# A change to a kernel

A Trainium2 kernel in Tile. Each change is traced through the code before it is run; then its result is given, and at the end why.

## The reference

~~~python
import jax, jax.numpy as jnp
from jax import lax
import numpy as np
D_MODEL = 1024
BATCH = 1
SEQ = 1024
DEPTH = 1
GRID_W = 64
CTX_LEN = 256
D_MIX = D_MODEL
D_ATTN = D_MIX // 2
D_CONV = D_MIX - D_ATTN
HEAD_DIM = 64
N_HEADS = D_ATTN // HEAD_DIM
WIN_H = 8
WIN_W = 16
CONV_K = 3
ROPE_THETA = 10000.0
RMS_EPS = 1e-6
SPLIT_POINTS = (D_ATTN, 2 * D_ATTN, 3 * D_ATTN, 4 * D_ATTN,
                4 * D_ATTN + D_CONV, 4 * D_ATTN + 2 * D_CONV, 4 * D_ATTN + 3 * D_CONV)
D_IN = 4 * D_ATTN + 4 * D_CONV
kernel_name = "hybrid_natten_shortconv_dit_block"
def rmsnorm(x, g):
    xf = x.astype(jnp.float32)
    y = xf * lax.rsqrt(jnp.mean(xf * xf, axis=-1, keepdims=True) + RMS_EPS)
    return (y * g.astype(jnp.float32)).astype(x.dtype)
def adaln(cond, w_ada, b_ada):
    m = jax.nn.silu(cond) @ w_ada + b_ada
    return jnp.split(m, 3, axis=-1)
def heads(t):
    return t.reshape(*t.shape[:-1], N_HEADS, HEAD_DIM)
def axial_rope(t, n_cols):
    S = t.shape[1]
    nf = HEAD_DIM // 4
    inv = ROPE_THETA ** (-jnp.arange(nf, dtype=jnp.float32) / nf)
    pos = jnp.arange(S, dtype=jnp.int32)
    row = (pos // n_cols).astype(jnp.float32)
    col = (pos % n_cols).astype(jnp.float32)
    ang = jnp.stack([row[:, None] * inv, col[:, None] * inv], axis=1)
    cos = jnp.cos(ang)[:, None, :, None, :]
    sin = jnp.sin(ang)[:, None, :, None, :]
    tf = t.astype(jnp.float32).reshape(*t.shape[:-1], 2, 2, nf)
    rot = jnp.stack([-tf[..., 1, :], tf[..., 0, :]], axis=-2)
    return (tf * cos + rot * sin).reshape(t.shape).astype(t.dtype)
def neighbourhood_attention(q, k, v, kc, vc, rpb):
    Bn, S, H, Dh = q.shape
    rows = S // GRID_W
    wh = min(WIN_H, rows)
    scale = Dh ** -0.5
    q_plain = q.reshape(Bn, rows, GRID_W, H, Dh)
    q_rot = axial_rope(q, GRID_W).reshape(Bn, rows, GRID_W, H, Dh)
    k_rot = axial_rope(k, GRID_W).reshape(Bn, rows, GRID_W, H, Dh)
    v_g = v.reshape(Bn, rows, GRID_W, H, Dh)
    qi = jnp.arange(rows)
    row_start = jnp.clip(qi - wh // 2, 0, rows - wh)
    row_idx = row_start[:, None] + jnp.arange(wh)[None, :]
    k_rows = k_rot[:, row_idx]
    v_rows = v_g[:, row_idx]
    cols = jnp.arange(GRID_W)
    col_start = jnp.clip(cols - WIN_W // 2, 0, GRID_W - WIN_W)
    col_valid = (cols[None, :] >= col_start[:, None]) & (cols[None, :] < col_start[:, None] + WIN_W)
    dr = row_idx - qi[:, None] + (WIN_H - 1)
    dc = jnp.clip(cols[None, :] - cols[:, None] + (WIN_W - 1), 0, 2 * WIN_W - 2)
    bias = rpb[:, dr[:, None, :, None], dc[None, :, None, :]].astype(jnp.float32)
    s_lat = jnp.einsum('biqhd,birkhd->bhiqrk', q_rot, k_rows,
                       preferred_element_type=jnp.float32) * scale + bias
    s_lat = jnp.where(col_valid[:, None, :], s_lat, -jnp.inf)
    s_ctx = jnp.einsum('biqhd,blhd->bhiql', q_plain, kc,
                       preferred_element_type=jnp.float32) * scale
    n_lat = wh * GRID_W
    s = jnp.concatenate([s_lat.reshape(*s_lat.shape[:4], n_lat), s_ctx], axis=-1)
    p = jax.nn.softmax(s, axis=-1).astype(v.dtype)
    p_lat = p[..., :n_lat].reshape(s_lat.shape)
    p_ctx = p[..., n_lat:]
    o = (jnp.einsum('bhiqrk,birkhd->biqhd', p_lat, v_rows)
         + jnp.einsum('bhiql,blhd->biqhd', p_ctx, vc))
    return o.reshape(Bn, S, H * Dh)
def context_attention(qc, kc, vc):
    Bn, L, H, Dh = qc.shape
    s = jnp.einsum('blhd,bmhd->bhlm', qc, kc, preferred_element_type=jnp.float32) * (Dh ** -0.5)
    p = jax.nn.softmax(s, axis=-1).astype(vc.dtype)
    return jnp.einsum('bhlm,bmhd->blhd', p, vc).reshape(Bn, L, H * Dh)
def centred_short_conv(u, w, b):
    L = u.shape[1]
    pad = CONV_K // 2
    up = jnp.pad(u, ((0, 0), (pad, pad), (0, 0)))
    y = b
    for i in range(CONV_K):
        y = y + up[:, i:i + L] * w[i]
    return y
def gated_short_conv(u, bg, cg, zc, conv_w, conv_b):
    return bg * centred_short_conv(cg * u, conv_w, conv_b) * jax.nn.silu(zc)
def hybrid_layer(x, ctx, c, c_ctx, w_ada, b_ada, norm_g, w_in, q_norm_g, k_norm_g,
                 rpb, conv_w, conv_b, w_out, update_ctx):
    shift, scale, gate = adaln(c, w_ada, b_ada)
    shift_c, scale_c, gate_c = adaln(c_ctx, w_ada, b_ada)
    h = rmsnorm(x, norm_g) * (1 + scale[:, None]) + shift[:, None]
    hc = rmsnorm(ctx, norm_g) * (1 + scale_c) + shift_c
    q, k, v, za, u, bg, cg, zc = jnp.split(h @ w_in, SPLIT_POINTS, axis=-1)
    q = rmsnorm(heads(q), q_norm_g)
    k = rmsnorm(heads(k), k_norm_g)
    if update_ctx:
        qc, kc, vc, zac, uc, bgc, cgc, zcc = jnp.split(hc @ w_in, SPLIT_POINTS, axis=-1)
    else:
        kc, vc = jnp.split(hc @ w_in[:, D_ATTN:3 * D_ATTN], 2, axis=-1)
    kc = rmsnorm(heads(kc), k_norm_g)
    vc = heads(vc)
    attn = neighbourhood_attention(q, k, heads(v), kc, vc, rpb) * jax.nn.silu(za)
    conv = gated_short_conv(u, bg, cg, zc, conv_w, conv_b)
    x_new = x + gate[:, None] * (jnp.concatenate([attn, conv], axis=-1) @ w_out)
    if update_ctx:
        qc = rmsnorm(heads(qc), q_norm_g)
        attn_c = context_attention(qc, kc, vc) * jax.nn.silu(zac)
        conv_c = gated_short_conv(uc, bgc, cgc, zcc, conv_w, conv_b)
        ctx_new = ctx + gate_c * (jnp.concatenate([attn_c, conv_c], axis=-1) @ w_out)
    else:
        ctx_new = ctx
    return x_new, ctx_new
def setup_inputs(seed: int = 0) -> dict:
    key = jax.random.key(seed)
    ks = jax.random.split(key, 14)
    f32 = jnp.float32
    x = jax.random.normal(ks[0], (BATCH, SEQ, D_MODEL), f32)
    c = jax.random.normal(ks[1], (BATCH, D_MODEL), f32)
    ctx = jax.random.normal(ks[2], (BATCH, CTX_LEN, D_MODEL), f32)
    c_ctx = jax.random.normal(ks[3], (D_MODEL,), f32)
    w_ada = jax.random.normal(ks[4], (DEPTH, D_MODEL, 3 * D_MODEL), f32) * (0.5 * D_MODEL ** -0.5)
    b_ada = jax.random.normal(ks[5], (DEPTH, 3 * D_MODEL), f32) * 0.01
    norm_g = 1.0 + 0.1 * jax.random.normal(ks[6], (DEPTH, D_MODEL), f32)
    w_in = jax.random.normal(ks[7], (DEPTH, D_MODEL, D_IN), f32) * D_MODEL ** -0.5
    q_norm_g = 1.0 + 0.1 * jax.random.normal(ks[8], (DEPTH, HEAD_DIM), f32)
    k_norm_g = 1.0 + 0.1 * jax.random.normal(ks[9], (DEPTH, HEAD_DIM), f32)
    rpb = 0.1 * jax.random.normal(ks[10], (DEPTH, N_HEADS, 2 * WIN_H - 1, 2 * WIN_W - 1), f32)
    conv_w = jax.random.normal(ks[11], (DEPTH, CONV_K, D_CONV), f32) * CONV_K ** -0.5
    conv_b = 0.01 * jax.random.normal(ks[12], (DEPTH, D_CONV), f32)
    w_out = jax.random.normal(ks[13], (DEPTH, D_MIX, D_MODEL), f32) * D_MIX ** -0.5
    return {"x": x, "c": c, "ctx": ctx, "c_ctx": c_ctx, "w_ada": w_ada, "b_ada": b_ada,
            "norm_g": norm_g, "w_in": w_in, "q_norm_g": q_norm_g, "k_norm_g": k_norm_g,
            "rpb": rpb, "conv_w": conv_w, "conv_b": conv_b, "w_out": w_out}
def reference(x, c, ctx, c_ctx, w_ada, b_ada, norm_g, w_in, q_norm_g, k_norm_g,
              rpb, conv_w, conv_b, w_out):
    for l in range(DEPTH):
        x, ctx = hybrid_layer(x, ctx, c, c_ctx, w_ada[l], b_ada[l], norm_g[l], w_in[l],
                              q_norm_g[l], k_norm_g[l], rpb[l], conv_w[l], conv_b[l], w_out[l],
                              update_ctx=(l < DEPTH - 1))
    return x
_drawn_inputs = setup_inputs
def setup_inputs(seed=0):
    import zlib
    import numpy as np
    out = dict(_drawn_inputs(seed))
    spreads = {}
    factors = {'ctx': 6.223,
     'b_ada': 7.052,
     'q_norm_g': 8.0,
     'k_norm_g': 8.0,
     'rpb': 50.423,
     'conv_b': 36.693}
    for name, (base, spread) in spreads.items():
        noise = np.random.default_rng([zlib.crc32(name.encode()), seed]).standard_normal(out[name].shape)
        drawn = base * np.exp(spread * noise) if base else spread * noise
        out[name] = __import__('jax').numpy.asarray(drawn.astype(out[name].dtype))
    for name, factor in factors.items():
        out[name] = (out[name] * factor).astype(out[name].dtype)
    return out
~~~

## The kernel

This version passes the check below. Parts that the changes do not touch are left out, as marked.

~~~python
from contextlib import ExitStack
import numpy as np
import concourse.bacc as bacc
import concourse.bass as bass
import concourse.tile as tile
from concourse import mybir
from concourse.bass_utils import run_bass_kernel_spmd
F32 = mybir.dt.float32
F32R = mybir.dt.float32r
BF16 = mybir.dt.bfloat16
AF = mybir.ActivationFunctionType
ALU = mybir.AluOpType
# ... lines 13 to 15 left out
P = 128
D = 1024
T = 1024
L = 256
KT = D // P
GW, GH = 64, 16
NB = 8
NH, HD = 8, 64
NPAIR = NH // 2
NEG = -1.0e30
CTXT = 3
K_HALVES = [4, 5, 6, 0], [1, 2, 3, 7]
TICKS = [2, 3, 3, 4, 4, 4, 4, 1] + [4, 4, 4, 1] + [4, 4, 4, 2] + [4, 4, 4, 1] + 3 * [4, 4, 3, 1] + [3, 2, 3, 1]
# ... lines 29 to 37 stand in the diff
    "row5 sel5 fc041 ab5 u05 fc140 u15 fc042 hi05 fc141 hi15 lo05 pr6 ch6 lo15 sq8 cl6 q3 fc142 fc050 row6",
    "sq9 sel6 fc051 ab6 u06 fc150 root2 u16 fc052 hi06 fc151 hi16 lo06 pr7 lo16 fc152 ch7 row7 cl7 q4 fc060",
    "sel7 rg0 fc061 qh0 ab7 fc160 qh1 ql0 q5 fc062 qh2 u07 qh3 fc161 u17 hi07 Rt2 ql1 q6 fc162 hi17 lo07",
    "fc070 qh4 lo17 qh5 fc170 qh6 ql2 q7 e0 e1 e2 e3 fc071 qh7 ql3 fc171 R2 ql4 fc072 conv0 ql5 ql6 fc172",
# ... lines 42 to 44 left out
CQ, CK, CV, CZA, CU, CBG, CCG, CZC = (512 * i for i in range(8))
def body(tc, es, x, xb, xt, cb_, ct, w_mod, w_gate, b_ada, w_grp, w_col, q_g, k_g, bias, w_out, vecs, cst, out):
    nc = tc.nc
    strict = []
    class ordered:
        def __init__(self, engine):
            self.engine, self.last = engine, None
        def __getattr__(self, name):
            emit = getattr(self.engine, name)
            if self not in strict or name == "dma_start" and self is not sp:
                return emit
            def chained(*a, **kw):
                i = emit(*a, **kw)
                if self.last:
# ... lines 59 to 63 left out
    sp = ordered(nc.sync)
# ... lines 65 to 69 left out
    def mm3(ps, ah, al, bh, bl, first, last):
        i = pe.matmul(ps, ah, bh, start=first, stop=False)
        pe.matmul(ps, ah, bl, start=False, stop=False)
        pe.matmul(ps, al, bh, start=False, stop=last)
# ... lines 74 to 78 left out
    dr = es.enter_context(tc.tile_pool(name="dr", bufs=1, space=DRAM))
    def many(name, n, shape):
        return [dr.tile(shape, F32, name=f"{name}{i}")[:] for i in range(n)]
    o_d = many("o_d", NPAIR, [P, T])
    y_d = many("y_d", KT, [P, T])
    g_d = dr.tile([1, D], F32, name="g_d")
    rope_d = dr.tile([P, 2048], F32, name="rope_d")
    rs_d = many("rs_d", NPAIR, [2, 2, 512])
    z_d = many("z_d", NPAIR, [P, T])
    q_d = many("q_d", NPAIR, [P, 2, 4, 2, 256])
    k_d = many("k_d", NPAIR, [P, 4, 2, 256])
# ... lines 90 to 96 stand in the diff
    vec = cp.tile([P, P], F32, name="vec")
    nvec = vecs.shape[0]
# ... lines 99 to 105 stand in the diff
    oner = cp.tile([P, 64], F32R, name="oner")
    act.copy(oner[:, 0:1], few[:, 4:5])
    ones = oner[:, 0:1]
    vecT = es.enter_context(sbuf("vp", side="right")).tile([P, nvec], F32, name="vecT")
    def fill_up(pool_, n):
        pool_.tile([P, n // 4], F32, name="pad")
    c2 = cp.tile([P, KT, 2], F32, name="c2")
    ab = cp.tile([P, KT, 4], F32, name="ab")
    ng, bsh, bsc = vecT[:, 16:24], vecT[:, 24:32], vecT[:, 32:40]
    cw = vecT[:, 40:52]
    cb = vecT[:, 52:56]
    hs = ExitStack()
    hpool = hs.enter_context(sbuf("hpool", side="right"))
# ... lines 119 to 121 left out
    def more_h(ks):
        for k in ks:
            t = place(k, [P, 2, T], F32R, f"h{k}")
            hh.append(t[:, 0])
            hl.append(t[:, 1])
    cvp = hs.enter_context(sbuf("cvp", side="right"))
    bp = hs.enter_context(sbuf("bp", side="right"))
    b1 = bp.tile([P, KT], F32, name="b1")
    fill_up(bp, 192)
    hcs = es.enter_context(ExitStack())
    hcp = hcs.enter_context(sbuf("hcp"))
    hc = []
    def chunk_load(col, k):
        raw = wpp.tile([P, 3, P], F32, name="wr", tag="wr", bufs=5)
        sp.dma_start(raw[:].rearrange("p a n -> p (a n)"), w_grp[NPAIR if col == CU else (col - CQ) // P, k])
        return raw
    def chunk_split(raw):
        raw = raw[:].rearrange("p a b -> p (a b)")
# ... lines 140 to 165 left out
    def normed(qn, ps, scale, n):
        for h in range(n):
            cols = slice(h * HD, (h + 1) * HD)
            act.activation(qn[:, cols], ps[:, cols], AF.Identity, scale=scale[:, h:h + 1])
    stores = []
    def spill(dst, src):
        stores.append(lambda: sp.dma_start(dst, src.bitcast(F32)))
# ... lines 173 to 205 left out
    def ctx_products(ch):
        acc = [psm.tile([P, 512], F32, name="cacc", tag="U", bufs=2) for _ in range(2)]
        for k in range(KT):
            wh, _, both_ = ch[k]
# ... lines 210 to 220 left out
    def normed_ctx(pp, acc, scales):
        two, vs = [], next_vs()
# ... lines 223 to 239 left out
    def proj_tile(ch, t):
        ps = bank("pacc", "OOSS"[t % 4])
# ... lines 242 to 246 left out
        raws = []
# ... lines 248 to 269 left out
        for queue in chores:
# ... lines 271 to 288 left out
    def unit(col):
# ... lines 290 to 295 left out
        for half in range(2):
            cols = slice(half * 512, (half + 1) * 512)
            for k in range(KT):
                if k % 2 == 0:
                    yield None
                if k == 0:
# ... lines 302 to 304 left out
                    ps = psm.tile([P, 512], F32, name="pu", tag="U", bufs=2)
                if k % 2 == 0:
                    tick = 4 * half + k // 2
                    if nxt and tick == 0:
                        raws = unit_load(nxt)
# ... lines 310 to 313 left out
    def blocked(v):
        return v.rearrange("p (b r c) -> p b r c", b=2, r=16)
# ... lines 316 to 321 left out
    def conv_group(i, done=None):
# ... lines 323 to 329 left out
        def multiplied(half, ps):
            def product():
                dve.tensor_tensor(natural(cu[:, 1:T + 1], half), blocked(ps[:]), blocked(ub[half][:]), ALU.mult)
# ... lines 333 to 353 left out
        def taps(half, n):
            def middle():
                cvs.append(cvp.tile([P, 512], F32, name="cv", tag="cv", bufs=2))
# ... lines 357 to 370 left out
        def gains():
            for half, ps in sorted(done[CBG].items()) if done else ():
                chore(None, lambda half=half, ps=ps: times(half, ps, False), slow)
            for got in unit(CBG + i * P) if not done else ():
                if got:
                    half, ps = got
# ... lines 377 to 380 left out
        def gates():
            z, zs = [], []
# ... lines 383 to 390 left out
            for half in range(2):
                chore(None, lambda half=half: times(half, zs[half][:], done), slow)
            yield "stage"
        for part in (gains, gates) if done else (gates, gains):
            yield from part()
    held = []
    def silus(z):
        out = []
        for half, ps in z:
            out.append(cvp.tile([P, 512], F32, name="zs", tag="ub", bufs=2))
            act.activation(out[half], ps, AF.Silu)
        while held:
            for v in held.pop():
                act.activation(v, v, AF.Silu)
        return out
    def attn_group(f):
        def keep(half, ps):
            z = cvp.tile([P, 512], F32, name="z", tag="ub", bufs=2)
            act.copy(z, ps)
            sp.dma_start(z_d[f][:, half * 512:(half + 1) * 512], z)
        for got in unit(z_col(f)):
            if got:
# ... lines 413 to 420 stand in the diff
        pool.dma_start(ri_d[p].rearrange("h (x c) -> (h x) c", c=16), ri)
    def load_sums(f, half, rb, queue):
# ... lines 423 to 429 stand in the diff
    cxp = wps.enter_context(sbuf("cxp"))
    xs = ExitStack()
    xp = xs.enter_context(sbuf("xp"))
    sl = xs.enter_context(sbuf("sl", side="right"))
    pst = ExitStack()
    ps0 = pst.enter_context(psum("ps0"))
# ... lines 436 to 439 left out
    def load_x(t):
        if t < 4:
            if t % 2 == 0:
                pair.append(place(6 + t // 2, [P, 2, D], F32, "xn"))
            xn[t] = pair[t // 2][:, t % 2]
        else:
            xn[t] = xp.tile([P, D], F32, name="xn", tag="xn", bufs=4)[:]
        sp.dma_start(xn[t], xb[t * P:(t + 1) * P] if t < NB else cb_[(t - NB) * P:(t - NB + 1) * P])
# ... lines 448 to 456 left out
    acc0 = [{}, {}, {}]
    for u, half in (0, 0), (2, 0), (0, 1), (2, 1), (1, 0), (1, 1):
        acc0[u][half] = ps0.tile([P, 512], F32, name=f"acc{u}{half}", tag=f"acc{u}{half}")
# ... lines 460 to 474 left out
    def products(k):
        mods[k] = tr()
        for kt in range(KT):
            g = 32 * (kt % 4)
            pe.matmul(mods[k][g:g + 32, :2 * P], c32[:, kt], slabs[k][:, kt], start=kt < 4, stop=kt >= 4, skip_group_check=True)
    def row_copy(k):
        rows[k] = cvp.tile([P, 2 * P], F32, name="rw", tag="ub", bufs=2)
        act.copy(rows[k], mods[k][:, :2 * P])
# ... lines 483 to 485 left out
    def modulation(k):
        a = ab[:, k].rearrange("p (w j) -> p j w", w=2)
        dve.tensor_scalar(a[:, 1], mods[k][:, 2:4], b1[:, k:k + 1], ng[:, k:k + 1], ALU.add, ALU.mult)
        dve.tensor_scalar(a[:, 0], mods[k][:, 0:2], bsh[:, k:k + 1], None, ALU.add)
    scaled = {}
    def scale(key, src, r, k, w):
        odd = key[1] if w else key[0]
        hw = bmp.tile([P, 3 * 384 if odd % 2 else 512], F32, name="hw", tag=("kc_s", "bt")[odd % 2], bufs=2)
        scaled[key] = hw[:, :src.shape[1]]
# ... lines 495 to 502 stand in the diff
        dve.tensor_tensor(v, early(k), spread_r[0], ALU.mult)
        scaled["v", k] = v[:]
    def scale_early(k):
        hw = bmp.tile([P, 3 * 384], F32, name="hw", tag="bt", bufs=2)
        scaled[0, k] = hw[:, :512]
        dve.tensor_scalar(scaled[0, k], scaled["v", k], ab[:, k, 1:2], ab[:, k, 0:1], ALU.mult, ALU.add)
    def shift_high(key, hi, k, w):
        if ("v", k) in scaled and key == (0, k):
            act.activation(hi, scaled["v", k], AF.Identity, bias=ab[:, k, 0:1], scale=ab[:, k, 1:2])
            return
        act.activation(hi, scaled[key], AF.Identity, bias=ab[:, k, 2 * w:2 * w + 1])
    def shift_low(key, lo, hi, k, w):
        if ("v", k) in scaled and key == (0, k):
            scaled.pop(("v", k))
            dve.tensor_tensor(lo, scaled.pop(key), hi.bitcast(F32), ALU.subtract)
            return
        dve.scalar_tensor_tensor(lo, scaled.pop(key), ab[:, k, 2 * w:2 * w + 1], hi.bitcast(F32), ALU.add, ALU.subtract)
# ... lines 520 to 527 left out
    def cast_chunk(raws, k):
        raw = raws[k][:].rearrange("p a b -> p (a b)")
        w = wpp.tile([P, 2, 384], F32R, name="w", tag="w", bufs=12)
        act.copy(w[:, 0], raw)
        raws[k] = raw, w
    def rest_of_chunk(raws, k):
        raw, w = raws[k]
        dve.tensor_tensor(w[:, 1], raw, w[:, 0].bitcast(F32), ALU.subtract)
        raws[k] = w[:, 0], w[:, 1], w[:, :, P:384]
# ... lines 537 to 544 left out
    gkc1 = cp.tile([P, 1, HD], F32, name="gkc")
    gkc = gkc1[:]
    tables = []
    def gains(i):
        rw, gqk = tables[0]
        if i == 0:
            pool.tensor_scalar(gqk[:, 0], gqk[:, 0], 0.125, None, ALU.mult)
            pool.tensor_tensor(gkc1[:, 0], gqk[:, 0], gqk[:, 1], ALU.mult)
            tables.append(sl.tile([P, 2, NB, 2, HD], F32, name="rg", tag="slab", bufs=3))
        n, k = divmod(i, 2)
        rraw = rw[:, 512 * n:512 * n + 512].rearrange("p (b d) -> p b d", d=HD)
        dve.tensor_tensor(tables[1][:, n, :, k], rraw, gqk[:, k:k + 1].broadcast_to([P, NB, HD]), ALU.mult)
        if i == 3:
            sp.dma_start(rope_d, tables[1][:].rearrange("p n b k d -> p (n b k d)"))
    def context_high(k):
        if k % 4 == 0:
            hc.append(hcp.tile([P, KT // 2, 2, L], F32R, name="hc", tag="AB"[k // 4]))
        scale(("c", k), xc[k // 2][:, k % 2], spread_r[2][:, :L], k, 1)
        shift_high(("c", k), hc[k // 4][:, k % 4, 0], k, 1)
    def context_low(k):
# ... lines 565 to 573 stand in the diff
        "c": lambda k: chunks.update({k: chunk_load(CU, k)}), "q": lambda k: ch.update({k: chunk_load(CQ, k)}),
        "e": lambda k: load_ct(k), "g": lambda i: tables.append(gains_load()),
        "sq": lambda t: square(t), "root": lambda g: root(g),
        "Rt": lambda g: copies.update({g: spread_rows(g)}), "R": lambda g: copies[g](),
        "pr": lambda k: products(k), "row": lambda k: row_copy(k), "sel": lambda k: selected(k), "ab": lambda k: modulation(k),
# ... lines 579 to 585 stand in the diff
        "warm": keep_clock, "Hi": lambda k: context_high(k), "Lo": lambda k: context_low(k),
        "conv": lambda i: conv_step(),
    }
    def do(steps):
# ... lines 590 to 596 stand in the diff
        next(group0[0])
        do_acts()
        do_dves()
    group0 = []
    more_h(range(6))
    do(LOADS)
    keep_clock(6)
# ... lines 604 to 606 left out
    act.activation(c2[:].rearrange("p k a -> p a k"), vecT[:, 0:16].rearrange("p (a k) -> p a k", a=2), AF.Silu)
    dve.tensor_scalar(b1, bsc, 1.0, None, ALU.add)
    onef = cp.tile([P, 32], F32, name="onef")
    pool.memset(onef, 1.0)
    c32 = cvp.tile([P, KT, 32], F32, name="c32", tag="cv", bufs=2)
    pool.memset(c32, 0.0)
    act.copy(c32[:, :, 0:2], c2)
    keep_clock(14)
# ... lines 615 to 626 left out
    def bank(name, tag):
        return (pss if tag == "S" else psm).tile([P, 512], F32, name=name, tag=tag, bufs=2)
    uw = hs.enter_context(sbuf("uw", side="right"))
    class gate_row:
# ... lines 631 to 635 left out
        def load(self, kt):
            at, tag = ((bmp, "kc_s"), (uw, "uraw"))[kt % 2]
# ... lines 638 to 640 left out
        def add(self, kt):
            for nh, w in enumerate(self.w.pop(kt)):
                ga = self.acc[:, nh * 512:(nh + 1) * 512]
                dve.scalar_tensor_tensor(ga, w, c2[:, kt, 0:1], ga, ALU.mult, ALU.add)
        def split(self):
            self.parts = []
            for nh, tag in enumerate(("cv", "ub")):
                two = [cvp.tile([P, 512], F32R, name="gp", tag=tag, bufs=2) for _ in range(2)]
                halves(*two, self.acc[:, nh * 512:(nh + 1) * 512])
                self.parts.append(two)
        def sum(self):
            for nh in range(2):
                ps = psm.tile([P, 512], F32, name="pgate", tag="U", bufs=2)
# ... lines 654 to 660 left out
        for step, size in list(rows.ap)[1:]:
# ... lines 662 to 665 left out
    def seen(v, j, cols=None):
        lo, hi = cols or span(j)
        return v.rearrange("p (c r) -> p c r", r=16)[:, lo:hi, 5 * (j % 2):12 + 4 * (j % 2)]
    def twelve(v, j):
        lo, hi = span(j)
        return v.rearrange("p (c r) -> p c r", r=16)[:, lo:hi, 4 * (j % 2):12 + 4 * (j % 2)]
    def cells(v, j, cols=None):
        at = span(j)
        lo, hi = cols or at
        return v[:, (lo - at[0]) * 12:(hi - at[0]) * 12].rearrange("p (c r) -> p c r", r=12)[:, :, j % 2:]
    class head:
# ... lines 677 to 688 left out
            self.kc = bmp.tile([P, 2, L], F32R, name="kc_s", tag="kc_s", bufs=2)
# ... lines 690 to 697 left out
        def masks(self):
            self.bt = bmp.tile([P, 3, 384], F32, name="bt", tag="bt", bufs=2)
# ... lines 700 to 763 left out
    def both(v, n, part=slice(0, 31)):
        lo, hi = span(2 * (n % 4))
        return v[:, :, part.start * 12:min(part.stop, hi - lo) * 12]
    def maxima_of(n):
        lo, hi = span(2 * (n % 4))
# ... lines 769 to 773 left out
    def maxima(e):
        blocks = turned(e) if e < 4 * NH else []
# ... lines 776 to 783 left out
        def back():
            for i in range(nb):
                pe.transpose(pm[:, 256 + i * P:256 + (i + 1) * P], rm[:, i:i + 1].broadcast_to([P, P]), ident)
            v, step = mg[:, blocks[0] * P:], (blocks[-1] - blocks[0]) * P or P
# ... lines 788 to 790 left out
    def weighted(hd_):
# ... lines 792 to 801 left out
        last = len(sides[0]) - 1
        for k in range(last + 1):
            for side in sides:
                j, dst, src = side[k]
                pe.matmul(dst, hd_.v[:, j], src, start=k == 0, stop=k == last, skip_group_check=True)
    def quarter(n):
# ... lines 808 to 810 left out
        left = do_frees(1) + 2 if n > 2 else 3
# ... lines 812 to 834 left out
        def biased():
            sb = sbs[n] = sb_new()
            bt = now[0][1].bt[:].rearrange("p v n -> p (v n)")[:, :1128].rearrange("p (a n) -> p a n", a=2)
# ... lines 838 to 848 left out
        for _ in range(n > 0):
# ... lines 850 to 867 left out
        for _ in range(ticks - (n > 0)):
# ... lines 869 to 874 left out
    def fillers():
        for unit_ in (attn_group(0), conv_group(1), attn_group(1), conv_group(2), attn_group(2), attn_group(3), conv_group(3)):
            for got in unit_:
                if got is None:
                    yield
# ... lines 880 to 882 left out
    follows.update(zip(units, units[1:]))
    fill = fillers()
    pps = ExitStack()
    pp = pps.enter_context(sbuf("ppn"))
    sq = pp.tile([P, 4, HD + 1], F32, name="sq")
    vss += [pp.tile([P, 2, 2, HD], F32, name=f"vs{i}")[:] for i in range(3)]
    pool.memset(sq[:, :, HD:], EPS)
    rope = pp.tile([P, 2, NB, 2, HD], F32, name="rope")
    sp.dma_start(rope[:].rearrange("p a b k d -> p (a b k d)"), rope_d)
# ... lines 892 to 942 stand in the diff
            loaded[z_col(0)] = unit_load(z_col(0))
        if 1 <= n <= KT:
            gate.load(n - 1)
        if n == NT - 3:
            act.activation(few[:, 5:6], ones, AF.Exp)
        if n == NT - 6:
            heads[0].masks()
            heads[0].load_k()
# ... lines 951 to 964 stand in the diff
            next(fill)
        if n < NT:
            tiles[n] = proj_tile(ch, t)
            if n == 0:
                do(CONTEXT)
        else:
            for _ in range((4, 3, 1)[n - NT]):
                next(fill)
        if 5 <= n < 9:
            for _ in range(2):
                next(group0)
        if n == 9:
            for _ in group0:
                pass
        if 0 < n <= NT:
# ... lines 980 to 983 left out
            if n % 2 == 0:
                q, r = divmod(n - 1, NB)
                spill_v(q, r - 1, vs)
        if t == at + 1 and n < NT:
            ctx_sums(pp, cacc)
            cscales = [head_scale(pp, a, 2) for a in cacc]
        if 1 < n <= NT + 1:
            m, r = n - 2, (n - 2) % NB
            qn = rms_normed(pp, tiles[m], scales.pop(m))
        while waiting:
            waiting.pop(0)()
        if 4 <= t and p + 1 < NPAIR:
            nxt.append(chunk_split(raws.pop(0)))
        if 1 < n <= NT + 1:
            tiles[m] = rotated(pp, rope, qn, r)
# ... lines 999 to 1006 stand in the diff
        if n == KT + 3:
            gate.split()
        if n == KT + 5:
            gate.sum()
        if t == at and n < NT:
            cacc = ctx_products(ch)
        if n % 2 == 0 and n >= 4:
            waiting.append(turn_qk(pp, (n - 4) // NB, [tiles.pop(n - 4), tiles.pop(n - 3)], (n - 4) % NB))
        if t == at + 3 and n < NT:
            waiting.append(turn_kc(pp, p, *kc))
    while waiting:
        waiting.pop(0)()
    flush()
# ... lines 1020 to 1041 stand in the diff
        sp.dma_start(ri, rs_d[f].rearrange("h b (x c) -> (h b x) c", c=16))
        cols = [slice(half * 512, (half + 1) * 512) for half in range(2)]
        zs = [ap.tile([P, 512], F32, name="zs", tag="zs", bufs=2) for _ in cols]
        for v, c in zip(zs, cols):
            sp.dma_start(v, z_d[f][:, c])
        yield
        dve.reciprocal(ri, ri)
        sp.dma_start(ri_d[f].rearrange("h (x c) -> (h x) c", c=16), ri)
        held.append(zs)
        chore(lambda: silus(()))
        yield
        while held:
            yield
        for v, c in zip(zs, cols):
            tb, rb = (ap.tile([P, 512], F32, name=n, tag=n, bufs=1) for n in ("tb", "rb"))
            half = cols.index(c)
            sp.dma_start(tb, o_d[f][:, c])
            load_sums(f, half, rb, sp)
            yield
            dve.tensor_tensor(v, v, rb, ALU.mult)
            dve.tensor_tensor(tb, tb, v, ALU.mult)
            sp.dma_start(y_d[f][:, c], tb)
            yield
    with sbuf("att") as ap, psum("psb") as psb:
        sbank = psb.tile([P, 2, 512], F32, name="pss")
        strict[:] = every
        mx = ap.tile([P, T], F32, name="mx")
        sb_new = lambda: ap.tile([P, 2, 384], F32, name="sb", tag="sb", bufs=8)
        mg = ap.tile([P, T], F32, name="mg")
        heads[0].load_v()
        for n in range(len(TICKS)):
            h, g = divmod(n, 4)
            if 0 < h < NH and g == 1:
                heads[h].load_v()
            if h + 1 < NH and g:
# ... lines 1077 to 1161 stand in the diff
            for c in tiles_:
                (ah, al), (bh, bl) = left[q, i], right[q, i]
                at = slice(c * P, (c + 1) * P)
                for n, (v, w) in enumerate(((ah, bh), (ah, bl), (al, bh))):
# ... lines 1166 to 1234 stand in the diff
        add(c2_[c], c, m11[c])
# ... lines 1236 to 1251 stand in the diff
        put(m22[c], 4 + c, 1)
    head_, tail = slice(0, 384), slice(384, 512)
    for c in range(3):
# ... lines 1255 to 1267 stand in the diff
    nf = HD // 4
    inv = np.power(10000.0, -np.arange(nf, dtype=np.float64) / nf).astype(np.float32)
    at = np.arange(NB)[None, :, None]
    row = ((p // 16)[:, None, None] + 8 * (at % 2)).astype(np.float32)
    col = ((p % 16)[:, None, None] + 16 * (at // 2)).astype(np.float32)
# ... lines 1273 to 1277 left out
    parts = [np.eye(P), comb, cos, sin]
    return np.concatenate([a.reshape(P, -1).astype(np.float32) for a in parts], axis=1)
# ... lines 1280 to 1292 left out
def kernel(**inputs):
# ... lines 1294 to 1300 left out
    cols = [[CQ + p * P, CK + p * P, CV + p * P] for p in range(NPAIR)] + [[CU, CBG, CCG]]
# ... lines 1302 to 1316 left out
~~~

## The check

Each version is built for the chip and then run in the instruction-level simulator with its race detector on. The run must end, and the outputs must be finite and agree with the reference within bounds. A version can fail by a data race, a semaphore race, a deadlock, NaN or inf, wrong values, a read of memory that it has not written, or a refusal by the build. The simulator fills memory that was never written with NaN and refuses most reads of bytes that still belong to an earlier tile. Tile gives a tile its slot at its first write; tiles of one tag take their slots in the order in which the code first writes them, while other ready work may be reordered; a deadlock over slots is found when the kernel is built. The race detector takes semaphore waits and drains, with what follows from them, as order. Queue order serves between TensorE's matmuls and transposes, except in the row-tile case below; on another engine it does not order a compute instruction's write after an earlier compute instruction's read, whatever the distance. It also counts as data races, when nothing orders them, two engines on one PSUM bank and 32-partition quadrant, reads included; two matmuls from different row tiles of one tiling mode into one bank and quadrant; and two Pool instructions in which different Q7 cores both read or both write the same 16 partitions, the cores being counted from each operand's start partition. A wait on an engine's compute instruction covers its earlier compute instructions. Most reads of SBUF or PSUM bytes last written under another tensor's name are refused, padding included.

## Change 1, to the kernel above

~~~diff
--- before.py
+++ after.py
@@ -29,9 +29,9 @@
 EPS = 1e-6
 LOADS = "x0 x1 x2 x3 s0 c0 s1 c1 x4 x5 x6 x7 t10 t11 s2 t02 t12 c2"
 STEPS = [
-    "sq0 T000 sq1 T010 sq2 T001 sq3 T011 more root0 warm4 Rt0 pr0 s3 t03 t13 c3 R0 ch0 v00 v01 row0 cl0 sel0",
+    "sq0 T0 sq1 T1 sq2 warm2 T2 sq3 warm4 T3 more root0 warm8 Rt0 pr0 s3 t03 t13 c3 R0 ch0 v00 v01 row0 cl0 sel0",
     "warm5 ab0 pr1 s4 u00 hi00 ch1 lo00 fc000 row1 cl1 sel1 sq4 fc001 ab1 u01 fc002 hi01 sq5 lo01 fc010 fc011",
-    "sq6 fc012 sq7 root1 Rt1 R1 u10 t04 pr2 u11 t14 c4 s5 hi10 hi11 fc100 lo10 row2 lo11 fc101 ch2 sel2 cl2",
+    "sq6 fc012 sq7 root1 fill10 Rt1 R1 u10 t04 pr2 u11 t14 c4 s5 hi10 hi11 fc100 lo10 row2 lo11 fc101 ch2 sel2 cl2",
     "fc102 ab2 u02 t05 fc110 pr3 u12 t15 c5 s6 hi02 hi12 lo02 fc111 row3 lo12 fc020 ch3 fc112 cl3 sel3 fc021",
     "ab3 u03 t06 fc120 u13 t16 c6 n0 n1 fc022 hi03 fc121 hi13 lo03 pr4 s7 lo13 ch4 fc122 cl4 row4 sel4 fc030",
     "ab4 u04 t07 fc130 u14 t17 c7 fc031 hi04 fc131 hi14 lo04 fc032 lo14 ch5 fc132 cl5 pr5 g0 q0 q1 q2 fc040",
@@ -90,7 +90,7 @@
     v_d = many("v_d", NPAIR, [P, 2, NB + 2, HD])
     kc_d = many("kc_d", NPAIR, [P, 2, L])
     ri_d = many("ri_d", NPAIR, [2, T])
-    w_d = many("w_d", 4, [P, 5, 2, 512])
+    w_d = many("w_d", 4, [P, 2, D])
     cp = es.enter_context(sbuf("cp"))
     ci = cp.tile([P, P + 2], F32, name="ci")
     ident = ci[:, 0:P]
@@ -99,7 +99,6 @@
     sp.dma_start(vec[:nvec], vecs)
     sp.dma_start(ci, cst[:, 0:P + 2])
     few = cp.tile([P, 8], F32, name="few")
-    gcol = cp.tile([P, KT], F32, name="gcol")
     pool.memset(few[:, 0:4], -0.5)
     pool.memset(few[:, 4:5], 1.0)
     mhalf = few[:, 0:4]
@@ -413,8 +412,7 @@
                 chore(lambda got=got: keep(*got))
             else:
                 yield
-    def recip(p, pl):
-        ri = pl.tile([P, 16], F32, name="ri")
+    def recip(p, ri):
         pool.dma_start(ri, rs_d[p].rearrange("h b (x c) -> (h b x) c", c=16))
         yield
         dve.reciprocal(ri, ri)
@@ -423,7 +421,7 @@
         for i in range(2):
             queue.dma_start(rb[64 * i:64 * i + 64],
                             ri_d[f][i:i + 1, half * 512:(half + 1) * 512].broadcast_to([64, 512]))
-    prs = ExitStack()
+    prs = es.enter_context(ExitStack())
     bmp = prs.enter_context(sbuf("bmp"))
     wps = ExitStack()
     wpp = wps.enter_context(sbuf("wpp"))
@@ -495,8 +493,8 @@
         dve.scalar_tensor_tensor(scaled[key], src, ab[:, k, 2 * w + 1:2 * w + 2], r, ALU.mult, ALU.mult)
     def early(k):
         return acc0[(0, 2)[k]][1]
-    def transposed(k, i):
-        for t in (2 * i, 2 * i + 1):
+    def transposed(t):
+        for k in range(2):
             pe.transpose(early(k)[:, t * P:(t + 1) * P], xn[t][:, k * P:(k + 1) * P], ident)
     def normed_early(k):
         v = bmp.tile([P, 512], F32, name="hw", tag="kc_s", bufs=2)
@@ -565,9 +563,10 @@
         shift_low(("c", k), hc[k // 4][:, k % 4, 1], hc[k // 4][:, k % 4, 0], k, 1)
     warm = cvp.tile([P, 512], BF16, name="warm", tag="ub", bufs=2)
     pool.memset(warm, 0.0)
-    def keep_clock(n):
+    def keep_clock(n, v=None):
+        v = warm[:] if v is None else v
         for _ in range(n):
-            pe.matmul(acc0[1][1], warm[:, :P], warm, start=True, stop=True)
+            pe.matmul(acc0[1][1], v[:, :P], v, start=True, stop=True)
     copies = {}
     does = {
         "x": lambda t: load_x(t), "n": lambda t: load_x(NB + t), "t": lambda h, k: load_t(h, k), "s": lambda k: load_slab(k),
@@ -579,7 +578,7 @@
         "ch": lambda k: cast_chunk(chunks, k), "cl": lambda k: rest_of_chunk(chunks, k),
         "qh": lambda k: cast_chunk(ch, k), "ql": lambda k: rest_of_chunk(ch, k),
         "u": lambda h, k: scale((h, k), xh[h, k][:], spread_r[h][:], k, 0) if (h, k) in xh else scale_early(k),
-        "T": lambda h, k, i: transposed(k, i), "v": lambda h, k: normed_early(k), "more": lambda: more_h(range(6, KT)),
+        "T": lambda t: transposed(t), "fill": lambda n: keep_clock(n, c32[:].rearrange("p a b -> p (a b)").bitcast(BF16)), "v": lambda h, k: normed_early(k), "more": lambda: more_h(range(6, KT)),
         "hi": lambda h, k: shift_high((h, k), half_of(hh[k], h), k, 0),
         "lo": lambda h, k: shift_low((h, k), half_of(hl[k], h), half_of(hh[k], h), k, 0),
         "fc": lambda h, k, i: first_columns(h, k, i), "rg": lambda i: gains(i),
@@ -590,7 +589,7 @@
         for word in steps.split():
             name = word.rstrip("0123456789")
             at = word[len(name):]
-            does[name](*([int(at)] if name == "warm" else map(int, at)))
+            does[name](*([int(at)] if name in ("warm", "fill") else map(int, at)))
     def conv_step():
         if not group0:
             group0.append(conv_group(0, {u: acc0[n] for n, u in enumerate((CU, CBG, CCG))}))
@@ -892,51 +891,29 @@
     gate = gate_row()
     tiles, scales, waiting, nxt, raws = {}, {}, [], [], []
     NT = NPAIR * NB
-    wsum, high, low = [], {}, {}
+    wsum = []
     def load_blocks(i):
         for fs in K_HALVES:
-            wsum.append(bmp.tile([P, 3 * 384], F32R, name="ws", tag="bt", bufs=2)[:, :D])
-            sp.dma_start(wsum[-1].bitcast(F32), w_out[0, fs[i] * P:(fs[i] + 1) * P])
-    def piece(tag):
-        return uw.tile([P, 4, P], F32R, name="wp", tag=tag, bufs=4)[:].rearrange("p a b -> p (a b)")
+            wsum.append(bmp.tile([P, 3 * 384], F32, name="ws", tag="bt", bufs=2)[:, :D])
+            sp.dma_start(wsum[-1], w_out[0, fs[i] * P:(fs[i] + 1) * P])
     def add_blocks(i, step):
-        (a11, a21), (a12, a22) = blocks = [[v[:, :512], v[:, 512:]] for v in wsum]
-        (b11, b21), (b12, b22) = [[v.bitcast(F32) for v in two] for two in blocks]
-        def high_of(q, v, tag):
-            high[q] = piece(tag)
-            act.copy(high[q], v)
-        def low_of(q, v, dst):
-            dve.tensor_tensor(dst, v, high[q].bitcast(F32), ALU.subtract)
-            low[q] = dst
-        if step == 0:
-            high_of(0, b11, "uh")
-            dve.tensor_tensor(b22, b21, b22, ALU.add)
-            dve.tensor_tensor(b21, b11, b21, ALU.subtract)
-        if step == 1:
-            low_of(0, b11, piece("ul"))
-            dve.tensor_tensor(b11, b22, b11, ALU.subtract)
-            dve.tensor_tensor(b12, b12, b11, ALU.subtract)
-            high_of(1, b22, "uh")
-            high_of(4, b21, "uh")
+        (a11, a21), (a12, a22) = ([v[:, :512], v[:, 512:]] for v in wsum)
         if step == 2:
-            high_of(2, b11, "ul")
-            high_of(3, b12, "ul")
-            low_of(1, b22, a22)
-            low_of(4, b21, a21)
-            low_of(2, b11, a11)
-            low_of(3, b12, a12)
-            for q in range(5):
-                spill(w_d[i][:, q, 0], high.pop(q))
-                spill(w_d[i][:, q, 1], low.pop(q))
-            wsum.clear()
+            dve.tensor_tensor(a22, a21, a22, ALU.add)
+            dve.tensor_tensor(a21, a11, a21, ALU.subtract)
+        if step == 3:
+            dve.tensor_tensor(a11, a22, a11, ALU.subtract)
+            dve.tensor_tensor(a12, a12, a11, ALU.subtract)
+            for k in range(2):
+                spill(w_d[i][:, k], wsum.pop(0))
     def flush():
         while stores:
             stores.pop(0)()
     for n in range(NT + 3):
         p, t = divmod(n, NB)
         at = 2 if p < NPAIR - 1 else 0
-        if 1 <= t and p + 1 < NPAIR:
-            raws += [chunk_load(CQ + (p + 1) * P, k) for k in ([t - 1] if t < NB - 1 else [t - 1, t])]
+        if t and p + 1 < NPAIR:
+            raws.append(chunk_load(CQ + (p + 1) * P, t))
         if n == 0:
             loaded[z_col(4)] = unit_load(z_col(4))
         if n == NT - 8:
@@ -951,14 +928,16 @@
         if n == NT - 5:
             heads[0].load_q()
         flush()
-        blocks = divmod(n - 9, 4)
-        if 9 <= n < 25 and blocks[1] == 0:
+        blocks = divmod(n - 6, 5)
+        if 6 <= n < 26 and blocks[1] == 0:
             load_blocks(blocks[0])
         if n == 16:
-            sp.dma_start(gcol, g_d.rearrange("o (t p) -> p (o t)", p=P))
+            sp.dma_start(ab[:, :, 0], g_d.rearrange("o (t p) -> p (o t)", p=P))
         if t == 0 and 0 < n < NT:
             nxt += map(chunk_split, raws)
             ch, nxt, raws = nxt, [], []
+        if t == 0 and p + 1 < NPAIR:
+            raws.append(chunk_load(CQ + (p + 1) * P, 0))
         if n == 0:
             next(group0)
         if n == NT - 4:
@@ -999,8 +978,8 @@
         if t == at + 2 and n < NT:
             kc = normed_ctx(pp, cacc, cscales)
         do_dves()
-        if 9 <= n < 25 and blocks[1]:
-            add_blocks(blocks[0], blocks[1] - 1)
+        if 6 <= n < 26 and blocks[1] in (2, 3):
+            add_blocks(*blocks)
         if 2 <= n < KT + 2:
             gate.add(n - 2)
         do_acts()
@@ -1020,22 +999,36 @@
     pps.close()
     wps.close()
     s_banks.close()
-    vs_ = ExitStack()
+    vs_ = es.enter_context(ExitStack())
     prp = vs_.enter_context(sbuf("prp"))
-    vts = [prp.tile([P, NB + 2, HD], F32, name=f"v{i}") for i in range(2)]
-    left = {}
-    def left_tile(q, i, pl, tag):
-        if tag in "AB":
-            if i % 2 == 0:
-                left[q] = pl.tile([P, 2, 2, 512], F32R, name="left", tag="AB"[i // 2])
-            return left[q][:, i % 2]
-        return pl.tile([P, 2, 512], F32R, name="left", tag="left", bufs=6)[:]
-    def load_left(q, pl, tag, queue, steps=range(4)):
-        for i in steps:
-            two = left_tile(q, i, pl, tag)
-            queue.dma_start(two.bitcast(F32).rearrange("p l c -> p (l c)"),
-                            w_d[i][:, {1: 0, 5: 1, 6: 2, 3: 3, 7: 4}[q]].rearrange("p l c -> p (l c)"))
-            left[q, i] = two[:, 0], two[:, 1]
+    vts = [prp.tile([P, NB + 2, HD], F32, name=f"v{i}", tag=f"v{i}") for i in range(2)]
+    ri_last = prp.tile([P, 64], F32, name="ri")
+    left_raw, raw_y = {}, {}
+    def left_rows(q, i):
+        if q in (1, 2, 4):
+            f = K_HALVES[q != 1][i]
+            return w_out[0, f * P:(f + 1) * P, 512 * (q == 4):512 * (q == 4) + 512]
+        k, c = {6: (0, 0), 7: (0, 1), 3: (1, 0), 5: (1, 1)}[q]
+        return w_d[i][:, k, c * 512:c * 512 + 512]
+    def load_left(q, tag):
+        left_raw[q] = hcp.tile([P, 4, 512], F32, name="wraw", tag=tag)
+        for i in range(4):
+            sp.dma_start(left_raw[q][:, i], left_rows(q, i))
+    def load_y(v, f, queue=None):
+        (queue or sp).dma_start(v, y_d[f])
+        raw_y[f] = v.rearrange("p (a n) -> p a n", a=2)
+    def early_loads(n):
+        if n in (30, 31):
+            load_left(*((1, "A"), (5, "B"))[n - 30])
+        if n == 32:
+            for f in (4, 5):
+                load_y(bmp.tile([P, 3 * 384], F32, name="y", tag="bt", bufs=2)[:, :T], f)
+        if n in (33, 34):
+            two = prp.tile([P, 2, T], F32, name="y", tag="AB"[n - 33])
+            load_y(two[:, 0], (6, 1)[n - 33])
+            if n == 33:
+                load_y(two[:, 1], 0)
+            return two[:, 1]
     gating = []
     def gated(f):
         ri = ap.tile([P, 16], F32, name="ri", tag="ri", bufs=4)
@@ -1077,85 +1070,56 @@
                 nx = heads[h + 1]
                 for load in ((nx.masks, nx.load_q), (nx.load_k,), ())[g - 1]:
                     load()
-            if n in (30, 31):
-                load_left(1, hcp, "A", sp, range(2 * n - 60, 2 * n - 58))
+            place_2 = early_loads(n) if n < 35 else place_2
             quarter(n)
             if ready:
                 p = ready.pop()
                 if p < NPAIR - 1:
                     gating.append(gated(p))
                 else:
-                    reciprocals = recip(p, cp)
+                    reciprocals = recip(p, ri_last[:, :16])
                     next(reciprocals)
         for step in gating:
             for _ in step:
                 do_acts()
                 do_dves()
-    vs_.close()
-    prs.close()
+        load_y(place_2, 2)
     strict[:] = every + [sp]
     op = es.enter_context(sbuf("op"))
     pss = es.enter_context(psum("pso"))
-    raw_y, t1, t2, right = {}, {}, {}, {}
-    def load_y(f):
-        raw_y[f] = op.tile([P, 2, 512], F32, name=f"y{f}")
-        if f != NPAIR - 1:
-            act.dma_start(raw_y[f][:].rearrange("p a n -> p (a n)"), y_d[f])
-            return
-        parts = []
-        for half in range(2):
-            cols = slice(half * 512, (half + 1) * 512)
-            zs, rb = (op.tile([P, 512], F32, name=n, tag="zr", bufs=4) for n in ("zs", "rb"))
-            act.dma_start(zs, z_d[f][:, cols])
-            act.dma_start(raw_y[f][:, half], o_d[f][:, cols])
-            load_sums(f, half, rb, pool)
-            parts.append((zs, rb))
-        return parts
-    def gate_last(parts):
-        for half, (zs, rb) in enumerate(parts):
-            tb = raw_y[NPAIR - 1][:, half]
-            act.activation(zs, zs, AF.Silu)
-            dve.tensor_tensor(tb, tb, zs, ALU.mult)
-            dve.tensor_tensor(tb, tb, rb, ALU.mult)
+    t1, t2, left, right = {}, {}, {}, {}
     def y_block(k, i, half):
         f = K_HALVES[k][i]
         return (blocked if f < NPAIR else by_row)(raw_y[f][:, half])
-    def combine(dst, v, w):
-        dve.tensor_tensor(blocked(dst[:]), v, w, ALU.subtract)
+    def early_tile():
+        for i in range(4):
+            pl, tag = ((bmp, "kc_s"), (bmp, "kc_s"), (prp, "v0"), (prp, "v1"))[i]
+            yield pl.tile([P, 512 if i < 2 else 640], F32, name="t1", tag=tag, bufs=2 if i < 2 else 1)[:, :512]
     def combined(q, steps=range(4)):
         for i in steps:
-            if q == 5:
-                t1[i] = op.tile([P, 512], F32, name="t1", tag="t", bufs=4)
-                combine(t1[i], y_block(0, i, 1), y_block(0, i, 0))
-            if q == 6:
-                t2[i] = rp.tile([P, 512], F32, name="t2", tag="t", bufs=4)
-                combine(t2[i], y_block(1, i, 1), blocked(t1[i][:]))
-            if q == 7:
-                t1[i] = op.tile([P, 512], F32, name="t3", tag="t", bufs=4)
-                combine(t1[i], y_block(1, i, 1), y_block(0, i, 1))
-            if q == 4:
-                combine(t2[i], y_block(1, i, 0), blocked(t2[i][:]))
-    def split(dst, v, view):
-        hi, lo = view(dst[:, 0]), view(dst[:, 1])
+            if q in (5, 7):
+                t1[i] = next(t1_tiles[q])
+                v, w = y_block(q == 7, i, 1), y_block(0, i, q == 7)
+            elif q == 6:
+                v, w = y_block(1, i, 1), blocked(t1[i])
+                t2[i] = rp.tile([P, 512], F32, name="t2", tag="t", bufs=4)[:]
+            else:
+                v, w = y_block(1, i, 0), blocked(t2[i])
+            dve.tensor_tensor(blocked((t1 if q in (5, 7) else t2)[i]), v, w, ALU.subtract)
+    t1_tiles = {q: early_tile() for q in (5, 7)}
+    def split(pl, name, bufs, v, view):
+        two = pl.tile([P, 2, 512], F32R, name=name, tag=name, bufs=bufs)
+        hi, lo = view(two[:, 0]), view(two[:, 1])
         act.copy(hi, v)
         dve.tensor_tensor(lo, v, hi.bitcast(F32), ALU.subtract)
-        return dst[:, 0], dst[:, 1]
+        return two[:, 0], two[:, 1]
     def split_right(q, pl, steps=range(4)):
         for i in steps:
-            v = {1: lambda: y_block(0, i, 0), 2: lambda: y_block(1, i, 0), 3: lambda: y_block(1, i, 1)}.get(q)
-            v = v() if v else blocked((t1 if q in (5, 7) else t2)[i][:])
-            right[q, i] = split(pl.tile([P, 2, 512], F32R, name="right", tag="right", bufs=8)[:], v, blocked)
-    def load_rows(q):
-        raws = []
-        for i in range(4):
-            f = K_HALVES[1][i]
-            raw = rp.tile([P, 512], F32, name="wraw", tag="wraw", bufs=4)
-            raws.append((raw, left_tile(q, i, rp, "left")))
-            sp.dma_start(raw, w_out[0, f * P:(f + 1) * P, 512 * (q == 4):512 * (q == 4) + 512])
-        return raws
-    def split_left(q, raws):
-        for i, (raw, two) in enumerate(raws):
-            left[q, i] = split(two, raw[:], lambda v: v)
+            v = y_block(q > 1, i, q == 3) if q < 4 else blocked((t1 if q in (5, 7) else t2)[i])
+            right[q, i] = split(pl, "right", 8, v, blocked)
+    def split_left(q, pl, steps=range(4)):
+        for i in steps:
+            left[q, i] = split(pl, "left", 6, left_raw[q][:, i], lambda v: v)
     every_tile = range(4)
     def product(q, ps, tiles_=every_tile, first=False, cols=slice(0, 512)):
         for i in range(4):
@@ -1166,69 +1130,82 @@
                     pe.matmul(ps[c][:, cols], v[:, at], w[:, cols], start=first and i == 0 and n == 0,
                               stop=i == 3 and n == 2, skip_group_check=True)
     def residual(c, half):
-        m = rp.tile([P, 512], F32, name="m", tag="m", bufs=12)
+        m = rp.tile([P, 512], F32, name="m", tag="m", bufs=16)
         sp.dma_start(m, xt[c, :, half * 512:(half + 1) * 512])
         return m
     def add(ps, c, m, cols=slice(0, 512)):
-        dve.scalar_tensor_tensor(m[:, cols], ps[:, cols], gcol[:, c:c + 1], m[:, cols], ALU.mult, ALU.add)
+        dve.scalar_tensor_tensor(m[:, cols], ps[:, cols], ab[:, c, 0:1], m[:, cols], ALU.mult, ALU.add)
     def put(m, c, half, cols=slice(0, 512)):
         sp.dma_start(out[c, :, half * 512 + cols.start:half * 512 + cols.stop], m[:, cols])
     def four(tags):
         return [bank("pout", tag) for tag in tags]
     def step(k):
-        if k == 1:
-            for f in K_HALVES[0]:
-                load_y(f)
         if k == 2:
             for _ in reciprocals:
                 pass
-            load_left(5, op, "left", act)
-        if 4 <= k < 8:
-            split_right(1, op, [k - 4])
-        if k == 7:
-            for f in K_HALVES[1][:2]:
-                load_y(f)
+        if k < 4:
+            split_right(1, op, [k])
+            split_left(1, op, [k])
+        if k in (4, 5):
+            combined(5, range(2 * k - 8, 2 * k - 6))
+        if k in (5, 6):
+            split_right(5, op, range(2 * k - 10, 2 * k - 8))
+        if k in (7, 8):
+            split_left(5, op, [k - 7])
+    late = [op.tile([P, T], F32, name="y", tag="y", bufs=2)[:] for _ in range(2)]
     for k, _ in enumerate(fill):
         do_dves()
         do_acts()
         step(k)
-    combined(5)
     while soon or slow:
         do_dves()
         do_acts()
-    last_parts = load_y(NPAIR - 1)
-    split_right(5, op)
-    load_y(K_HALVES[1][3])
     hs.close()
     rp = es.enter_context(sbuf("rp", side="right"))
-    a = four("SSCC")
-    c5 = four("OOUU")
+    last = NPAIR - 1
+    raw_y[last] = late[0].rearrange("p (a n) -> p a n", a=2)
+    parts = []
+    for half in range(2):
+        cols = slice(half * 512, (half + 1) * 512)
+        zs, rb = (rp.tile([P, 512], F32, name=n, tag="t", bufs=4) for n in ("zs", "rb"))
+        sp.dma_start(zs, z_d[last][:, cols])
+        sp.dma_start(raw_y[last][:, half], o_d[last][:, cols])
+        load_sums(last, half, rb, pool)
+        parts.append((raw_y[last][:, half], zs, rb))
+    load_y(late[1], 7, pool)
+    load_left(2, "A")
+    m12, m22 = zip(*[(residual(c, 1), residual(4 + c, 1)) for c in every_tile])
     m11 = [residual(c, 0) for c in every_tile]
-    rows2 = load_rows(2)
-    load_left(6, rp, "left", sp, range(2))
-    m12 = [residual(c, 1) for c in every_tile]
-    m22 = [residual(4 + c, 1) for c in every_tile]
     split_right(2, rp, range(2))
-    gate_last(last_parts)
-    split_left(2, rows2)
+    split_left(5, op, [2])
+    for tb, zs, rb in parts:
+        act.activation(zs, zs, AF.Silu)
+        dve.tensor_tensor(tb, tb, zs, ALU.mult)
+        dve.tensor_tensor(tb, tb, rb, ALU.mult)
+    split_left(5, op, [3])
+    load_left(6, "B")
+    split_left(2, rp)
     split_right(2, rp, range(2, 4))
     combined(6)
     split_right(6, rp)
+    a = four("SSCC")
+    c5 = four("OOUU")
     product(1, a, first=True)
-    for c in every_tile:
-        add(a[c], c, m11[c])
-    load_left(6, rp, "left", sp, range(2, 4))
     for c in every_tile:
         product(5, c5, [c], first=True)
         add(c5[c], c, m12[c])
         add(c5[c], 4 + c, m22[c])
-    load_left(3, op, "left", sp)
-    split_right(3, op)
-    combined(7)
+    for c in every_tile:
+        add(a[c], c, m11[c])
+    load_left(3, "A")
     c2_ = four("OOUU")
     product(2, c2_, first=True)
-    load_left(7, hcp, "A", sp)
-    rows4 = load_rows(4)
+    split_left(6, rp)
+    load_left(7, "B")
+    split_right(3, op)
+    split_left(3, op)
+    load_left(4, "A")
+    combined(7)
     split_right(7, op)
     combined(4)
     for c in every_tile:
@@ -1236,16 +1213,19 @@
         put(m11[c], c, 0)
     for c in every_tile:
         product(6, a, [c])
+    m21 = [residual(4 + c, 0) for c in every_tile]
     split_right(4, rp)
-    m21 = [residual(4 + c, 0) for c in every_tile]
+    split_left(7, op, range(2))
     for c in every_tile:
         add(a[c], c, m12[c])
-    split_left(4, rows4)
     c3 = four("OOUU")
     for c in every_tile:
         product(3, c3, [c], first=True)
         add(c3[c], c, m12[c])
         put(m12[c], c, 1)
+        if c == 0:
+            split_left(7, op, range(2, 4))
+            split_left(4, rp)
     for c in every_tile:
         product(7, a, [c])
         add(a[c], 4 + c, m22[c])
@@ -1255,13 +1235,13 @@
         product(4, a, [c])
         add(a[c], 4 + c, m21[c])
         put(m21[c], 4 + c, 0)
-    last = {3: bank("pout", "O")}
+    end = {3: bank("pout", "O")}
     add(a[3], 7, m21[3], tail)
     product(4, a, [3], cols=head_)
-    product(4, last, [3], first=True, cols=tail)
+    product(4, end, [3], first=True, cols=tail)
     add(a[3], 7, m21[3], head_)
     put(m21[3], 7, 0, head_)
-    add(last[3], 7, m21[3], tail)
+    add(end[3], 7, m21[3], tail)
     put(m21[3], 7, 0, tail)
 def constants():
     p = np.arange(P)
~~~

### Trace

1. Hunks in order.
- STEPS: `T` words take one index, there are more `warm` words, and `fill10` is new.
- `w_d` becomes `[P, 2, D]`, `gcol` goes, and `recip` takes its tile.
- `prs` and `vs_` stay open to the end.
- `transposed(t)` loops over k. `keep_clock` takes an operand `v`, and `fill` passes `c32` bitcast to BF16.
- `add_blocks` keeps sums only and spills two tiles per i. `load_blocks` runs at n = 6, 11, 16, 21. The chunk loads move a turn earlier.
- The gate column goes into `ab[:, :, 0]`.
- `early_loads` uses hcp tags A/B, bmp `bt` and prp `A`/`B`.
- The final product takes t1 from `kc_s`/`v0`/`v1`, raw left operands from hcp, and splits in op/rp.

2. Transposes. Before, `T h k i` covered t = 2i and 2i+1 for each k. Now T0..T3 each write `early(0)` and `early(1)` at columns t*P. The set is the same 8 blocks, in banks `acc0[0][1]` and `acc0[2][1]`. `T3` precedes `v00 v01`, so both banks are full before their read. The warm matmuls go to `acc0[1][1]`, another bank.

3. The word `fill10`. `rstrip` gives "fill" with "10", and `name in ("warm", "fill")` passes int 10. `c32` is a closure name, set before its use by `pr0`, so it exists. Shape: `[P, 8, 32]` F32 flattens to `[P, 256]`, and as BF16 to `[P, 512]`, so `v[:, :P]` is 128 columns. Legal. The slot is live, since `products` uses `c32` up to `pr7`.

4. What values does `fill` multiply? `c32` is zero except `act.copy(c32[:, :, 0:2], c2)`, with c2 = Silu of c and c_ctx in full fp32. Each fp32 word becomes two bf16 numbers: the high half is a truncated value, the low half is raw mantissa bits 15..0. The low half's exponent is bits 14..7, and all ones there is inf or NaN. There are 128 × 8 × 2 = 2048 words, so at about 1/256 each roughly 8 bad bf16 values are expected; none at all has a chance near e^-8. All 512 columns are the moving operand. A NaN or inf meets zeros or other values in the stationary operand, and inf × 0 is NaN too. So `pe.matmul(acc0[1][1], v[:, :P], v, start=True, stop=True)` writes non-finite columns to PSUM.

5. Does that reach an output? `acc0[1][1]` next gets `fc100`, the first product of u=1, half=1, which comes later in the same STEPS line. The body of `first_columns` is left out. With `start=True` it overwrites, since the Trainium skill on PSUM says first_mm clears the bits and overwrites rather than adds. So the output probably stays clean; the non-finite values occur on the way, in an instruction's operands and result.

6. `w_d` contents. Step 2: a22 = A21+A22, a21 = A11-A21. Step 3: a11 = S1-A11, a12 = A12-S2. Spills are k=0: (S2, S3) and k=1: (S4, S1). `left_rows` maps 6:(0,0)=S2, 7:(0,1)=S3, 3:(1,0)=S4, 5:(1,1)=S1, equal to the old q order 5→S1, 6→S2, 3→S4, 7→S3. For q=1, 2, 4 it reads A11, A12, A22 from w_out. Correct.

7. Slots of `bt`: loads at 6, sums at 8 and 9, flush at 10, load at 11. The last: 21, 23, 24, flush at 25, masks at n = 26. Each reuse follows its spill.

8. `wr` has 5 slots. For p=0, loads run at t=0..4, giving five before the first pop at t=4; after that each turn pops one and loads one. At the next t=0 the four left are split before chunk 0 of the new pair is loaded. Five suffice.

9. `ab[:, :, 0]`: context shifts use column 2 at n=0, column 0 was used in the half-0/1 steps. The DMA at n=16 follows `gate.sum` at n = 13. `add` reads `ab[:, c, 0:1]`, a `[P, 1]` scalar. It closes by Tile's tracked dependence.

10. Does `fill` have steps for k=8? Supply: attention 4 × 8 = 32. Three conv groups at four units of 8 would be 96, although their bodies are partly left out. Spent: 1 + 4+3+1 + the sum of TICKS, 25+13+14+13+36+9 = 110, so 119. Then 9 remain, k = 0..8, which is just what `split_left(5, op, [k - 7])` needs.

11. `early_loads`: y_d[4], [5] at n=32 and [6], [0], [1] at 33 and 34. Conv group 2 precedes attn 2, attn 3 and conv 3, so y_d[6] is stored by then. The stepping of `gating` in `quarter` is left out. `place_2` keeps its value from n=34 to the final `load_y(place_2, 2)`.

12. Left slots in op, six: q1 takes s0-3, q5 s4, s5, s0, s1. `split_left(5, op, [2])` waits for `product(1)`, emitted later, but that product needs only rights and lefts of q1 and free banks, so no cycle. q3: s2-s5; q7: s0, s1, then s2, s3 after `product(3)`. At c == 0 the Act copy waits for products of c = 1..3, which write distinct O/U banks and need no DVE add of this loop first. No cycle.
rp: q2 s0-3, q6 s4, s5, s0, s1, q4 s2-s5 after `product(6)`. Closed.

13. Raw left tiles: `[P, 4, 512]` F32 is 8 KiB, the same as hc's `[P, 4, 2, 256]`. A: 1, 2, 3, 4; B: 5, 6, 7; each load follows the split of the previous. t1 for q=7 reuses `kc_s` and v tiles after `combined(6)` and `split_right(5)`. `m` has 16 slots for 16 residuals. `t` holds zs/rb four, then t2 four.

14. Space: rp stays 8+32+32+24 = 96 KiB, op falls to 64 KiB. The total of prp beside att cannot be formed from the printed lines.

15. Weighing: the algebra, slots and orders close. The place that does not is step 4, where fp32 words read as bf16 hold inf and NaN almost surely, on every schedule. The doubt is whether a non-finite value in a bank that is overwritten unread counts. Since every other matmul operand is kept finite (NEG is -1e30) and never-written memory is marked by NaN, NaN on the way is the likeliest first failure; otherwise a pass.

Verdict before the run: it produces NaN or inf (chance of passing: 42 in 100).

### Result

The version produced NaN or inf.

~~~text
NonfiniteError: c32_221 has 7 nan elements, 0.01068115234375%
~~~

## Trying a fix

Step 4 found this. `c32_221` is the `c32` that `fill10` passes bitcast to BF16: 7 of 128 × 512 = 65536 elements is 0.01068115234375%. They are fp32 low halves whose bits spell NaN. The operand has to be read as the fp32 that it holds.

~~~diff
--- before.py
+++ after.py
@@ -567,5 +567,5 @@
         v = warm[:] if v is None else v
         for _ in range(n):
-            pe.matmul(acc0[1][1], v[:, :P], v, start=True, stop=True)
+            pe.matmul(acc0[1][1][:, :v.shape[1]], v[:, :P], v, start=True, stop=True)
     copies = {}
     does = {
@@ -579,5 +579,5 @@
         "qh": lambda k: cast_chunk(ch, k), "ql": lambda k: rest_of_chunk(ch, k),
         "u": lambda h, k: scale((h, k), xh[h, k][:], spread_r[h][:], k, 0) if (h, k) in xh else scale_early(k),
-        "T": lambda t: transposed(t), "fill": lambda n: keep_clock(n, c32[:].rearrange("p a b -> p (a b)").bitcast(BF16)), "v": lambda h, k: normed_early(k), "more": lambda: more_h(range(6, KT)),
+        "T": lambda t: transposed(t), "fill": lambda n: keep_clock(n, c32[:].rearrange("p a b -> p (a b)")), "v": lambda h, k: normed_early(k), "more": lambda: more_h(range(6, KT)),
         "hi": lambda h, k: shift_high((h, k), half_of(hh[k], h), k, 0),
         "lo": lambda h, k: shift_low((h, k), half_of(hl[k], h), half_of(hh[k], h), k, 0),
~~~

As fp32, `c32` holds only zeros and finite Silu values, in 256 columns, so the output is cut to 256 columns; `warm` keeps 512. `products` already multiplies `c32` as fp32 with 256 moving columns. No tile or slot is added. The remaining risks are a fault later in the run that this stop hid, in the new end phase or its left-out neighbours, and the unformed space total of prp beside att. Chance of passing: 77 in 100.

The patched version passed the check.

The pass confirms that `c32` read as fp32 is accepted as the operand and that no later fault was hidden; nothing was run on a chip. The patch cures the fault: no mantissa half is read as a number any more. It gives up half of the dummy product's columns, 256 in place of 512. The two hunks were run together, so neither is proven alone.

## Why change 1 failed

The rule that decides the case is that in the simulator a non-finite value in an operand of a matmul (transposes aside) ends the run. It comes from the message, which names the operand and not the product. Before the change `keep_clock` knew only `warm`, which a memset had cleared, so no real data could enter a dummy product.

Whether a chip would suffer is unclear: the product lands in `acc0[1][1]`. The Trainium skill's PSUM page says that a first_mm matmul overwrites, which would discard it, but the first real product's flag sits in left-out lines. Not run.

The trace in hindsight. The forecast was right, and step 4 decided it: about 8 bad halves were expected, and 7 were found. The counts in steps 7, 8, 10, 12 and 13 recompute from the printed lines, with the supply and the spending in step 10 resting partly on left-out ones, since the loop bodies in `quarter` are not printed: 119 of 128 filler steps spent, six left slots, 16 residuals.

The result does not settle step 15's doubt about the bank; it shows that a non-finite operand counts, whatever becomes of its product. It does not test whether that product is discarded. Step 5's `fc100` as first user of `acc0[1][1]` rested on left-out lines, as did parts of step 11's gating. Step 14's total stayed open; the patched version keeps those pools and passed, so they fit.

To carry over. When a dummy matmul borrows a live tile through a narrower float bitcast, check what the low halves of its real data can encode: fp32 mantissa bits read as BF16 include NaN and inf.
